# A change to a kernel

A Trainium2 kernel in Tile. Each change is traced through the code before it is run; then its result is given, and at the end why.

## The inputs

From the reference program:

~~~python
D_MODEL = 1024
BATCH = 1
SEQ = 256
DEPTH = 2
HEAD_DIM = 64
DIFF_W = (D_MODEL * 3 // 8)
DELTA_W = (D_MODEL * 3 // 8)
CONV_CH = D_MODEL - DIFF_W - DELTA_W
DIFF_HEADS = DIFF_W // HEAD_DIM
DIFF_DIM = HEAD_DIM // 2
DELTA_HEADS = DELTA_W // HEAD_DIM
CONV_WIDTH = 31
SHORT_CONV = 3
CHUNK = 64
Q_BLOCK = 128
D_FF = 4 * D_MODEL
IN_W = 2 * CONV_CH + 3 * DIFF_W + 4 * DELTA_W + 4 * DELTA_HEADS
NORM_EPS = 1e-6
GRID_W = 64
CTX_LEN = 256
N_MIXERS = 2
N_MLA_LAYERS = (DEPTH + N_MIXERS - 1) // N_MIXERS
N_POOL_LAYERS = DEPTH // N_MIXERS
MLA_HEADS = 8
QK_NOPE_DIM = 128
QK_ROPE_DIM = 64
V_HEAD_DIM = 128
Q_LORA_RANK = 384
KV_LORA_RANK = 256
MLA_IN_DIM = Q_LORA_RANK + KV_LORA_RANK + QK_ROPE_DIM
ROPE_THETA = 10000.0
POOL_WINDOWS = (2, 4, 8, 16)
N_POOL_GROUPS = 4
POOL_GROUP_DIM = D_MODEL // N_POOL_GROUPS
PEER_HEADS = 8
PEER_N_KEYS = 128
PEER_N_EXPERTS = PEER_N_KEYS * PEER_N_KEYS
PEER_QUERY_DIM = 256
PEER_HALF = PEER_QUERY_DIM // 2
PEER_TOPK = 16
def setup_inputs(seed=0):
    out = dict(first_inputs(seed))
    for name, value in second_inputs(seed + 1).items():
        if name != "x":
            out[name + "_2"] = value
    return out
def setup_inputs(seed=0):
    import zlib
    import numpy as np
    out = dict(_drawn_inputs(seed))
    spreads = {}
    factors = {'conv_ln_b': 4.242,
     'ctx_2': 8.0,
     'c_ctx_2': 6.676,
     'b_mod_2': 3.368,
     'mla_w_in_2': 2.962,
     'mla_q_norm_2': 8.0,
     'mla_kv_norm_2': 8.0,
     'mla_w_uq_2': 5.65,
     'mla_w_ukv_2': 2.893,
     'mla_w_o_2': 2.788,
     'pool_scale_2': 5.185}
    for name, (base, spread) in spreads.items():
        noise = np.random.default_rng([zlib.crc32(name.encode()), seed]).standard_normal(out[name].shape)
        drawn = base * np.exp(spread * noise) if base else spread * noise
        out[name] = jnp.asarray(drawn.astype(out[name].dtype))
    for name, factor in factors.items():
        out[name] = (out[name] * factor).astype(out[name].dtype)
    return out
~~~

## The kernel

This version passes the check below. Parts that the changes do not touch are left out, as marked.

~~~python
import math
from contextlib import ExitStack, contextmanager
import numpy as np
import concourse.bass as bass
import concourse.tile as tile
from concourse import mybir
F32 = mybir.dt.float32
FR = mybir.dt.float32r
BF = mybir.dt.bfloat16
I32 = mybir.dt.int32
U32 = mybir.dt.uint32
AF = mybir.ActivationFunctionType
OP = mybir.AluOpType
AX = mybir.AxisListType
PSUM = bass.MemoryType.PSUM
P = 128
NT = 2
D = 1024
KC = 8
SEQ = 256
H6 = 6
EPS = 1e-6
# ... lines 23 to 75 left out
    off, cols = {}, []
# ... lines 77 to 79 left out
        off[k] = (at, at + v.shape[1])
        at += v.shape[1]
        cols.append(v)
    return off, np.concatenate(cols, axis=1)
# ... lines 84 to 102 left out
    parts = [("pre_mix", feat(inp["pre_mix_w"][l])), ("pre_mlp", feat(inp["pre_mlp_w"][l])),
             ("cw", conv_taps(inp["conv_dw_w"][l])),
             ("cb", feat(inp["conv_dw_b"][l])), ("lnw", feat(inp["conv_ln_w"][l])), ("lnb", feat(inp["conv_ln_b"][l])),
             ("subln", np.concatenate([inp["diff_subln_w"][l]] * 2)[:, None]),
             ("dnw", np.concatenate([inp["delta_norm_w"][l]] * 2)[:, None]),
             ("gcw", np.ascontiguousarray(inp["delta_conv_w"][l].reshape(3, 9, P).transpose(2, 1, 0)).reshape(P, 27))]
# ... lines 109 to 132 left out
        lo, hi = np.clip(t - w // 2, 0, SEQ), np.clip(t + w // 2, 0, SEQ)
# ... lines 134 to 192 left out
def body(tc, I, out, taps=None, parts=("b1",)):
    nc = tc.nc
    V, S, G, T, Y = nc.vector, nc.scalar, nc.gpsimd, nc.tensor, nc.sync
    taps = taps or {}
    with ExitStack() as ctx:
        cst = ctx.enter_context(tc.tile_pool(name="cst", bufs=1))
        wst = ctx.enter_context(tc.tile_pool(name="wst", bufs=1))
# ... lines 200 to 202 left out
        def ps(shape, name, tag="mm"):
            if tag == "ab":
                tag = "aabb"[turn[0] % 4]
                turn[0] += 1
            return psp.tile(shape, F32, name=name, tag=tag, bufs=BANKS[tag], padded_shape=[P, 512] if len(shape) == 2 else None)
        def acc4(name):
            return [[ps([P, 512], f"{name}{b}{j}", tag="ab"[b]) for j in range(2)] for b in range(NT)]
        def flat(ap, off, dims):
            return bass.AP(tensor=ap.tensor, offset=ap.offset + off, ap=dims)
        def bcast_row(ap, off, n):
            return flat(ap, off, [[0, P], [1, n]])
# ... lines 214 to 216 left out
            tc.cur_priority = p
            yield
            tc.cur_priority = old
        mcol = cst.tile([P, 2, 48], F32, name="mcol")
# ... lines 221 to 243 stand in the diff
                T.matmul(out_ap, a(k), b(k), start=start and i == 0, stop=stop and i == len(seq) - 1)
        def rstd(pool, ss, n, eps, m, tag, scale=None):
            v = pool.tile([P, m], F32, name="rs_v", tag=tag + "v")
            sh = pool.tile([P, m], I32, name="rs_s", tag=tag + "s")
            yi = pool.tile([P, m], I32, name="rs_y", tag=tag + "y")
            u = pool.tile([P, m], F32, name="rs_u", tag=tag + "u")
            V.tensor_scalar(v, ss, RS_K / n if scale is None else scale, RS_K * eps, op0=OP.mult, op1=OP.add)
            V.tensor_scalar(sh, v.bitcast(I32), 1, None, op0=OP.logical_shift_right)
            V.tensor_scalar(yi, sh, -1.0, float(0x5F1FFFF9 - 2 ** 31), op0=OP.mult, op1=OP.add)
            y = yi.bitcast(F32)
            def sqv():
                if m == 1:
                    V.scalar_tensor_tensor(u, y, v, y, op0=OP.mult, op1=OP.mult)
                else:
                    V.tensor_tensor(u, y, y, OP.mult)
                    V.tensor_tensor(u, u, v, OP.mult)
            sqv()
            V.scalar_tensor_tensor(y, u, -RS_A, y, op0=OP.add, op1=OP.mult)
            sqv()
            V.scalar_tensor_tensor(u, u, -10.0 / 3.0 / RS_B ** 2, u, op0=OP.add, op1=OP.mult)
            V.scalar_tensor_tensor(y, u, 5.0 / RS_B ** 4, y, op0=OP.add, op1=OP.mult)
            return y
# ... lines 266 to 280 left out
        def norm_T(wvec, hT, later=None):
            with ExitStack() as nx:
                pool = later or nx.enter_context(tc.tile_pool(name="nrm", bufs=1))
                hH, hL = hT
                ss = pool.tile([P, NT], F32, name="ss")
                rs = []
                pts = [ps([P, 2, NT, P], "pt", tag="c" if k2 == 3 else "mm") for k2 in range(KC // 2)]
                dg = None if later else pool.tile([P, NT, P], F32, name="dg")
                def power(b):
                    junk = pool.tile([P, D], BF, name="junk", tag="junk", bufs=2)
                    S.activation(junk, xt[:, b, :], AF.Square, accum_out=ss[:, b:b + 1])
                    return rstd(pool, ss[:, b:b + 1], D, EPS, 1, f"nr{b}")
                for b in range(NT):
                    if not later:
                        V.tensor_scalar(dg[:, b, :], ident, power(b), None, op0=OP.mult)
                    for k in range(KC):
                        dst, src = pts[k // 2][:, k % 2, b, :], xt[:, b, k * P:(k + 1) * P]
                        if later:
                            T.transpose(dst, src, ident)
                        else:
                            T.matmul(dst, src, dg[:, b, :], start=True, stop=True)
                for k in range(KC):
                    src = pts[k // 2][:, k % 2].rearrange("p b t -> p (b t)")
                    S.activation(hH[:, k, :], src, AF.Copy, scale=wvec[:, k:k + 1])
                    V.scalar_tensor_tensor(hL[:, k, :], src, wvec[:, k:k + 1], hH[:, k, :].bitcast(F32),
                                           op0=OP.mult, op1=OP.subtract)
                if later:
                    for b in range(NT):
                        r = power(b)
                        r2 = pool.tile([P, 1], F32, name="r2", tag=f"r2{b}")
                        r4 = pool.tile([P, 1], F32, name="r4", tag=f"r4{b}")
                        V.tensor_tensor(r2, r, r, OP.mult)
# ... lines 313 to 320 stand in the diff
                    for k in range(KC):
                        T.transpose(pts[k // 2][:, k % 2, b, :], x[:, b, k * P:(k + 1) * P], ident)
                for k2 in range(KC // 2):
                    h = pool.tile([P, 2, SEQ], F32, name="hm", tag="hm", bufs=2)
                    for kk in range(2):
                        k = 2 * k2 + kk
                        src = pts[k2][:, kk].rearrange("p b t -> p (b t)")
                        S.activation(hH[:, k, :], src, AF.Identity, scale=A[:, k:k + 1], bias=B[:, k:k + 1])
                        V.tensor_scalar(h[:, kk, :], src, A[:, k:k + 1], B[:, k:k + 1], op0=OP.mult, op1=OP.add)
                    ks = slice(2 * k2, 2 * k2 + 2)
                    V.tensor_tensor(hL[:, ks, :], h, hH[:, ks, :].bitcast(F32), OP.subtract)
# ... lines 332 to 338 stand in the diff
                Y.dma_start(vec, I[f"vec{l}"])
                def W(k):
                    a, b = V1[k]
                    return vec[:, a:b]
                rowA = lp.tile([P, 152], F32, name="rowA")
                Y.dma_start(rowA, bcast_row(I[f"row{l}"], 2048, 152))
                yp = tc.alloc_tile_pool(name=f"yp{l}", bufs=1, side="right")
                yT = (yp.tile([P, KC, SEQ], FR, name="yH"), yp.tile([P, KC, SEQ], FR, name="yL"))
                mixer(l, W, rowA, yT)
                with tc.tile_pool(name=f"ro{l}", bufs=1) as rp:
# ... lines 349 to 394 stand in the diff
                for b in bs:
                    for j in range(2):
                        sl = slice(512 * j, 512 * j + 512)
                        ts = slice(P * b, P * b + P)
                        mm3(acc[b][j], lambda k: aT[0][:, k, ts], lambda k: aT[1][:, k, ts],
                            lambda k: wh[:, sl], lambda k: wl[:, sl], [k], k == 0, k == units - 1)
            return acc
        def resid(pool, l, aT, wname, units, pw, extra=None, rs=None):
            prow = pool.tile([P, D], F32, name="prow", tag="prow", bufs=1)
            Y.dma_start(prow, bcast_row(I[f"row{l}"], R1[pw][0], D))
            acc = tok_mm(aT, I[f"{wname}{l}"], units, extra)
            for b in range(NT):
                r2, r4 = rs[b] if rs else (1.0, None)
                ss = pool.tile([P, 2], F32, name="rss", tag="rss", bufs=2)
                t = pool.tile([P, D], F32, name="rt", tag="rt", bufs=2)
                for j in range(2):
                    sl = slice(512 * j, 512 * j + 512)
                    junk = pool.tile([P, 512], BF, name="rjunk", tag="rjunk", bufs=2)
                    S.activation(junk, acc[b][j], AF.Square, accum_out=ss[:, j:j + 1])
                    V.scalar_tensor_tensor(t[:, sl], acc[b][j], r2, prow[:, sl], op0=OP.mult, op1=OP.mult)
                s2 = pool.tile([P, 1], F32, name="rs2", tag="rs2", bufs=2)
                V.tensor_tensor(s2, ss[:, 0:1], ss[:, 1:2], OP.add)
                r = rstd(pool, s2, D, EPS, 1, f"rr{b}", scale=r4)
                for j in range(2):
                    sl = slice(512 * j, 512 * j + 512)
                    V.scalar_tensor_tensor(xt[:, b, sl], t[:, sl], r, xt[:, b, sl], op0=OP.mult, op1=OP.add)
        def mixer(l, W, rowA, yT):
            mp = tc.alloc_tile_pool(name=f"mp{l}", bufs=1)
            ac = tc.alloc_tile_pool(name=f"ac{l}", bufs=1, side="right")
            hp = tc.alloc_tile_pool(name=f"hp{l}", bufs=1, side="right")
            hH, hL = hp.tile([P, KC, SEQ], FR, name="hH"), hp.tile([P, KC, SEQ], FR, name="hL")
            norm_T(W("pre_mix"), (hH, hL))
            gp = tc.alloc_tile_pool(name=f"gp{l}", bufs=1, side="right")
# ... lines 428 to 505 left out
            sc = tc.alloc_tile_pool(name=f"sc{l}", bufs=1, side="right")
            mid["yv"] = sp.tile([P, 2, 24, 64], F32, name="yv")
            mid["wT"] = sp.tile([P, 2, 3, SEQ], F32, name="wT")
            with tc.tile_pool(name=f"sv{l}", bufs=1) as sv:
# ... lines 510 to 588 left out
                        sc = ps([P, SEQ], "sc", tag="b")
# ... lines 590 to 607 left out
                    aT = pool.tile([P, 2, P], F32, name="aT", tag="aT", bufs=2)
# ... lines 609 to 770 left out
            B = sc.tile([P, 2, 8, 3, 64], F32, name="B")
# ... lines 772 to 917 left out
        def mod_start(pool, i):
            n = 2 if i == 0 else 1
            rows = pool.tile([P, n, D], F32, name="crow")
            Y.dma_start(rows.rearrange("p a d -> p (a d)"), flat(I["cc"], 0, [[0, P], [1, n * D]]))
            S.activation(rows, rows, AF.Silu)
            return rows
        def mod_unit(pool, rows, i, n):
            w = pool.tile([P, D], F32, name="mdw", tag="mdw", bufs=3)
            Y.dma_start(w, flat(I[f"w_mod{i}"], n * P * D, [[D, P], [1, D]]))
            for who in range(2 if i == 0 and n < 16 else 1):
                junk = pool.tile([P, D], BF, name="mdj", tag="mdj", bufs=1)
                dst = mctx[:, n:n + 1] if who else mcol[:, i, n:n + 1]
                V.tensor_tensor_reduce(junk, w, rows[:, who, :], 1.0, 0.0, OP.mult, OP.add, dst)
        def mod_end(pool, i):
# ... lines 932 to 939 stand in the diff
            T.transpose(pt[:48, :], mcol[:, i, :], ident)
            mr = pool.tile([48, P], F32, name="mdr", tag="mdr", bufs=1)
            S.copy(mr, pt[:48, :])
            Y.dma_start(dm, mr)
        def mod_AB(pool, i, j, ln=None, ctx_=False):
            m = mctx if ctx_ else mcol[:, i, :]
            sh, sc = m[:, 24 * j:24 * j + 8], m[:, 24 * j + 8:24 * j + 16]
            A = pool.tile([P, 8], F32, name="mA", tag=f"mA{int(ctx_)}")
            if ln is None:
                V.tensor_scalar(A, sc, 1.0, None, op0=OP.add)
                return A, sh
            B = pool.tile([P, 8], F32, name="mB", tag="mB")
            c = 32 * ln[0] + 16 * ln[1]
            V.scalar_tensor_tensor(A, sc, 1.0, lnf[:, c:c + 8], op0=OP.add, op1=OP.mult)
            V.scalar_tensor_tensor(B, sc, 1.0, lnf[:, c + 8:c + 16], op0=OP.add, op1=OP.mult)
            V.tensor_tensor(B, B, sh, OP.add)
            return A, B
        def post_norm(pool, acc, i, j, nxt=None):
# ... lines 958 to 963 left out
            if nxt:
                A, B = mod_AB(pool, nxt[0], nxt[1], (i, j))
            xn = pool.tile([P, NT, D], F32, name="xn")
            for b in range(NT):
                st = pool.tile([P, 2, 6], F32, name="pst", tag="pst", bufs=2)
                mv = pool.tile([P, 2], F32, name="pmv", tag="pmv", bufs=2)
                for q in range(2):
                    sl = slice(512 * q, 512 * q + 512)
                    t = pool.tile([P, 512], F32, name="pnt", tag="pnt", bufs=2)
                    V.tensor_tensor(t, acc[b][q], gate[:, sl], OP.mult)
                    V.scalar_tensor_tensor(xt[:, b, sl], xt[:, b, sl], 4.0 ** 0.25, t, op0=OP.mult, op1=OP.add)
                    V.bn_stats(st[:, q, :], xt[:, b, sl])
                V.bn_aggr(mv, st)
                r = rstd(pool, mv[:, 1:2], 1.0, 1e-5, 1, f"pn{b}")
                V.tensor_scalar(xn[:, b, :], xt[:, b, :], mv[:, 0:1], r, op0=OP.subtract, op1=OP.mult)
            if nxt:
                mod_T(xn, A, B, nxt[2])
# ... lines 981 to 987 stand in the diff
                Y.dma_start(g5, I["mla_g"])
                rope = mp.tile([P, NT, 2, 32], F32, name="rope")
# ... lines 990 to 996 stand in the diff
                    cos = rope[:, b, 0, None, :].to_broadcast([P, nh, 32])
                    sin = rope[:, b, 1, None, :].to_broadcast([P, nh, 32])
                    t1 = pool.tile([P, 8, 32], F32, name="rt1", tag="rt1", bufs=2)[:, :nh]
                    t2 = pool.tile([P, 8, 32], F32, name="rt2", tag="rt2", bufs=2)[:, :nh]
                    V.tensor_tensor(t1, x1, cos, OP.mult)
                    V.tensor_tensor(t2, x2, sin, OP.mult)
                    V.tensor_tensor(dst[:, :, 0:32], t1, t2, OP.subtract)
# ... lines 1004 to 1018 stand in the diff
                            ts = slice(P * b, P * b + P)
                            for j, sl in ((0, slice(0, 384)), (1, slice(384, 704))):
# ... lines 1021 to 1074 stand in the diff
                        wh = wh[:, :n].rearrange("p (k c) -> p k c", k=3)
                        wl = wl[:, :n].rearrange("p (k c) -> p k c", k=3)
                        for b in range(NT):
                            ts = slice(P * b, P * b + P)
# ... lines 1079 to 1085 stand in the diff
                        wl = wl[:, :n].rearrange("p (k c) -> p k c", k=3)
                        pt = ps([P, 2, SEQ], "pqn")
                        for i in range(2):
# ... lines 1089 to 1130 stand in the diff
                            pe = ap_.tile([P, 512], F32, name="mpe", tag="mpe", bufs=2)
                            z = ap_.tile([P, 1], F32, name="mz", tag="mz", bufs=3)
                            S.activation(pe, sc, AF.Exp, scale=scale, bias=nm, accum_out=z)
                            V.reciprocal(z, z)
                            V.tensor_scalar(pe, pe, z, None, op0=OP.mult)
                            pt = ps([P, 4, P], "ppT")
                            for kb in range(4):
                                T.transpose(pt[:, kb, :], pe[:, P * kb:P * kb + P], ident)
                            S.copy(pT[:, :, ts], pt)
# ... lines 1140 to 1147 stand in the diff
        def pool_mix(ip, hxT, hT):
            with ExitStack() as mx:
                mp = mx.enter_context(tc.tile_pool(name="pm", bufs=1))
                psc = mp.tile([P, 8], F32, name="psc")
                Y.dma_start(psc, I["pool_scale"])
                bands = mp.tile([P, 4, NT, SEQ], F32, name="bands")
                Y.dma_start(bands.rearrange("p g b t -> p (g b t)"), I["bands"])
                zt = mp.tile([P, NT, D], F32, name="zt")
                acc = tok_mm(hxT, I["pool_w_in"], 8)
                ip.release()
                for b in range(NT):
                    for j in range(2):
                        (S.copy if j else V.tensor_copy)(zt[:, b, 512 * j:512 * j + 512], acc[b][j])
                pT = [mp.tile([P, 8, SEQ], FR, name=f"plT{n}") for n in "HL"]
                yT = [mp.tile([P, 8, SEQ], FR, name=f"pyT{n}") for n in "HL"]
# ... lines 1163 to 1169 left out
                for g in range(4):
                    wh, wl = wunit(I["pool_w_grp"], g * P * n, n)
# ... lines 1172 to 1183 left out
                with tc.tile_pool(name="pmo", bufs=1) as op_:
                    post_norm(op_, acc, 1, 0, (1, 1, hT))
        UH = 14
        def peer(i, up, hT, nxt):
# ... lines 1188 to 1194 left out
            tk = tc.alloc_tile_pool(name=f"tk{i}", bufs=1, side="right")
# ... lines 1196 to 1262 left out
                sq = tk.tile([P, 2, P], F32, name="fsq", tag="fsq", bufs=1)
# ... lines 1264 to 1291 left out
            with tc.tile_pool(name=f"gp{i}", bufs=1, side="right") as gp:
# ... lines 1293 to 1323 left out
            with tc.tile_pool(name=f"vp{i}", bufs=1, side="right") as vp:
# ... lines 1325 to 1328 left out
                for e2, bs in [(e, (0, 1)) for e in range(P - 2)] + [(e, (b,)) for b in range(NT) for e in (P - 2, P - 1)]:
                    if e2 not in ws:
                        raw = wst.tile([P, WMAX], F32, name="wraw", tag="wraw", bufs=4)
# ... lines 1332 to 1335 left out
                        if e2 % 2 == 0:
                            wH = vp.tile([P, 2, SEQ], FR, name="wH", tag="wH", bufs=2)
                            wL = vp.tile([P, 2, SEQ], FR, name="wL", tag="wL", bufs=2)
                            src = Sg[:, e2:e2 + 2, :]
                            S.copy(wH, src)
                            V.tensor_tensor(wL, src, wH.bitcast(F32), OP.subtract)
                    vh, vl = ws[e2]
                    for b in bs:
                        ts = slice(P * b, P * b + P)
                        for j in range(2):
                            sl = slice(512 * j, 512 * j + 512)
                            mm3(acc[b][j], lambda k: wH[:, e2 % 2, ts], lambda k: wL[:, e2 % 2, ts],
                                lambda k: vh[:, sl], lambda k: vl[:, sl], [0], e2 == 0, e2 == P - 1)
                if rows is not None:
                    mod_end(vp, 1)
            sgp.release()
            pp.release()
            if nxt is not None:
# ... lines 1354 to 1370 stand in the diff
                return (1, 0, hx["t"])
            peer(0, up, hT, mk)
            tap("xb0", xt)
            if "peer1" in parts:
                hx["p"].release()
                hx["u"].release()
                return
            pool_mix(hx["p"], hx["t"], hx["h"])
            tap("xa1", xt)
            peer(1, hx["u"], hx["h"], None)
        if "b1" in parts:
            b1p = tc.alloc_tile_pool(name="b1p", bufs=1)
            cs = b1p.tile([P, C_ARR.shape[1] - P], F32, name="cs")
            Y.dma_start(cs, I["consts"][:, P:])
            def C(k):
                a, b = C_OFF[k]
                return cs[:, a - P:b - P]
            oh16 = b1p.tile([P, 16, P], FR, name="oh16")
            G.dma_start(oh16.rearrange("p m c -> p (m c)"), I["oh16"])
            ndist = b1p.tile([P, NT, SEQ], BF, name="ndist")
# ... lines 1391 to 1397 stand in the diff
        Y.dma_start(out.rearrange("(b p) d -> p b d", p=P), xt)
def kernel(**inputs):
    import concourse.bacc as _bacc
    from concourse.bass_utils import run_bass_kernel_spmd as _run
# ... lines 1402 to 1407 left out
    out = nc.dram_tensor("out_0", (SEQ, D), F32, kind="ExternalOutput").ap()
    with tile.TileContext(nc, schedule_with_timeline_sim=True) as tc:
        body(tc, aps, out, parts=("b1", "b2"))
    r = _run(nc, [arrays], core_ids=[0])
    return r.results[0]["out_0"].reshape(1, SEQ, D)
~~~

## The check

Each version is built for the chip and then run in the instruction-level simulator with its race detector on. The run must end, and the outputs must be finite and agree with the reference within bounds. A version can fail by a data race, a semaphore race, a deadlock, NaN or inf, wrong values, a read of memory that it has not written, or a refusal by the build. The simulator fills memory that was never written with NaN and refuses most reads of bytes that still belong to an earlier tile. Tile gives a tile its slot at its first write; tiles of one tag take their slots in the order in which the code first writes them, while other ready work may be reordered; a deadlock over slots is found when the kernel is built.

## Change 1, to the kernel above

~~~diff
--- before.py
+++ after.py
@@ -221,23 +221,25 @@
         mctx = cst.tile([P, 16], F32, name="mctx")
         lnf = cst.tile([P, 64], F32, name="lnf")
         Y.dma_start(lnf, I["lnf"])
+        bcol0 = cst.tile([P, 16], F32, name="bcol0")
+        Y.dma_start(bcol0, I["b_mod"][:, 0:16])
         ident = cst.tile([P, P], F32, name="ident")
         Y.dma_start(ident, I["consts"][:, 0:P])
         xt = cst.tile([P, NT, D], F32, name="xt")
         Y.dma_start(xt, I["x"].rearrange("(b p) d -> p b d", p=P))
         WMAX = 4 * TOK_W
-        def load_w(ap, off, n, name="wraw"):
+        def load_w(ap, off, n, stride=None):
             raw = wst.tile([P, WMAX], F32, name="wraw", tag="wraw", bufs=4)
-            Y.dma_start(raw[:, :n], flat(ap, off, [[n, P], [1, n]]))
+            Y.dma_start(raw[:, :n], flat(ap, off, [[stride or n, P], [1, n]]))
             return raw
-        def split_w(raw, n):
-            h = wst.tile([P, WMAX], FR, name="wh", tag="wh", bufs=3)
-            lo = wst.tile([P, WMAX], FR, name="wl", tag="wl", bufs=2)
+        def split_w(raw, n, pool=None, bufs=0):
+            h = (pool or wst).tile([P, WMAX], FR, name="wh", tag="wh", bufs=bufs if pool else 3)
+            lo = (pool or wst).tile([P, WMAX], FR, name="wl", tag="wl", bufs=bufs if pool else 2)
             S.copy(h[:, :n], raw[:, :n])
             V.tensor_tensor(lo[:, :n], raw[:, :n], h[:, :n].bitcast(F32), OP.subtract)
             return h, lo
-        def wunit(ap, off, n):
-            return split_w(load_w(ap, off, n), n)
+        def wunit(ap, off, n, pool=None, bufs=0):
+            return split_w(load_w(ap, off, n), n, pool, bufs)
         def mm3(out_ap, lh, ll, rh, rl, ks, start, stop):
             seq = [(lh, rh, k) for k in ks] + [(lh, rl, k) for k in ks] + [(ll, rh, k) for k in ks]
             for i, (a, b, k) in enumerate(seq):
@@ -313,8 +315,9 @@
                         V.scalar_tensor_tensor(r4, r2, RS_K / D, r2, op0=OP.mult, op1=OP.mult)
                         rs.append((r2, r4))
                 return rs
-        def mod_T(x, A, B, hT):
-            with tc.tile_pool(name="mdt", bufs=1) as pool:
+        def mod_T(x, A, B, hT, pool=None):
+            with ExitStack() as mx:
+                pool = pool or mx.enter_context(tc.tile_pool(name="mdt", bufs=1))
                 hH, hL = hT
                 pts = [ps([P, 2, NT, P], "pt", tag="c" if k2 == 3 else "mm") for k2 in range(KC // 2)]
                 for b in range(NT):
@@ -332,7 +335,7 @@
         def tap(name, src):
             if name in taps:
                 Y.dma_start(taps[name], src)
-        def block1(l):
+        def block1(l, early=None):
             with ExitStack() as lx:
                 lp = lx.enter_context(tc.tile_pool(name=f"lp{l}", bufs=1))
                 vec = lp.tile([P, I[f"vec{l}"].shape[1]], F32, name="vec")
@@ -349,46 +352,55 @@
                     resid(rp, l, yT, "w_out", KC, "post_mix")
                 yp.release()
                 tap(f"xm{l}", xt)
-                with ExitStack() as mx:
-                    fp = mx.enter_context(tc.tile_pool(name=f"fp{l}", bufs=1))
-                    hT = (fp.tile([P, KC, SEQ], FR, name="hH"), fp.tile([P, KC, SEQ], FR, name="hL"))
-                    rs = norm_T(W("pre_mlp"), hT, fp)
-                    gH = fp.tile([P, 32, SEQ], FR, name="gH")
-                    gL = fp.tile([P, 32, SEQ], FR, name="gL")
-                    n = KC * P
-                    rows = mod_start(fp, 0) if "b2" in parts else None
-                    todo = list(range(16)) if l == 0 else list(range(16, 48))
-                    def extra():
-                        if rows is not None and todo:
-                            mod_unit(fp, rows, 0, todo.pop(0))
-                    for u in range(16):
-                        if l == 1 or u % 2:
-                            extra()
-                        pt = ps([P, 2, SEQ], "pf")
-                        for i in range(2):
-                            wh, wl = wunit(I[f"ff1{l}"], (2 * u + i) * P * n, n)
-                            wh = wh[:, :n].rearrange("p (k c) -> p k c", k=KC)
-                            wl = wl[:, :n].rearrange("p (k c) -> p k c", k=KC)
-                            mm3(pt[:, i, :], lambda k: wh[:, k, :], lambda k: wl[:, k, :],
-                                lambda k: hT[0][:, k, :], lambda k: hT[1][:, k, :], range(KC), True, True)
-                        r = fp.tile([P, 2, SEQ], F32, name="fr", tag="fr", bufs=2)
-                        sq = fp.tile([P, 2, SEQ], F32, name="fsq", tag="fsq", bufs=2)
-                        S.activation(r, pt, AF.Relu)
-                        G.tensor_tensor(sq, r, r, OP.mult)
-                        S.copy(gH[:, 2 * u:2 * u + 2, :], sq)
-                        V.tensor_tensor(gL[:, 2 * u:2 * u + 2, :], sq, gH[:, 2 * u:2 * u + 2, :].bitcast(F32), OP.subtract)
-                    resid(fp, l, (gH, gL), "ff2", 32, "post_mlp",
-                          lambda k: extra() if k % (2 if l else 4) == 1 else None, rs)
-                    if l == 1 and rows is not None:
-                        mod_end(fp, 0)
+                fp = tc.alloc_tile_pool(name=f"fp{l}", bufs=1)
+                fh = tc.alloc_tile_pool(name=f"fh{l}", bufs=1, side="right")
+                hT = (fh.tile([P, KC, SEQ], FR, name="hH"), fh.tile([P, KC, SEQ], FR, name="hL"))
+                rs = norm_T(W("pre_mlp"), hT, fp)
+                gH = fp.tile([P, 32, SEQ], FR, name="gH")
+                gL = fp.tile([P, 32, SEQ], FR, name="gL")
+                n = KC * P
+                rows = mod_start(fp, 0) if "b2" in parts else None
+                todo = list(range(16)) if l == 0 else list(range(16, 48))
+                def extra():
+                    if rows is not None and todo:
+                        mod_unit(fp, rows, 0, todo.pop(0))
+                for u in range(16):
+                    if l == 1 or u % 2:
+                        extra()
+                    pt = ps([P, 2, SEQ], "pf")
+                    for i in range(2):
+                        wh, wl = wunit(I[f"ff1{l}"], (2 * u + i) * P * n, n)
+                        wh = wh[:, :n].rearrange("p (k c) -> p k c", k=KC)
+                        wl = wl[:, :n].rearrange("p (k c) -> p k c", k=KC)
+                        mm3(pt[:, i, :], lambda k: wh[:, k, :], lambda k: wl[:, k, :],
+                            lambda k: hT[0][:, k, :], lambda k: hT[1][:, k, :], range(KC), True, True)
+                    r = fp.tile([P, 2, SEQ], F32, name="fr", tag="fr", bufs=2)
+                    sq = fp.tile([P, 2, SEQ], F32, name="fsq", tag="fsq", bufs=2)
+                    S.activation(r, pt, AF.Relu)
+                    G.tensor_tensor(sq, r, r, OP.mult)
+                    S.copy(gH[:, 2 * u:2 * u + 2, :], sq)
+                    V.tensor_tensor(gL[:, 2 * u:2 * u + 2, :], sq, gH[:, 2 * u:2 * u + 2, :].bitcast(F32), OP.subtract)
+                fh.release()
+                if l == 0 and rows is not None:
+                    V.tensor_tensor(mctx, mctx, bcol0, OP.add)
+                def during(k):
+                    if k % (2 if l else 4) == 1:
+                        extra()
+                    if k == 16 and early:
+                        early()
+                resid(fp, l, (gH, gL), "ff2", 32, "post_mlp", during, rs)
+                if l == 1 and rows is not None:
+                    mod_end(fp, 0)
+                fp.release()
                 tap(f"x{l}", xt)
-        def tok_mm(aT, wap, units, extra=None):
+        def tok_mm(aT, wap, units, extra=None, deep=2, pool=None):
             acc = acc4("acc")
-            order = [(k, (0, 1)) for k in range(units - 2)] + [(k, (b,)) for b in range(NT) for k in (units - 2, units - 1)]
+            order = [(k, (0, 1)) for k in range(units - deep)]
+            order += [(k, (b,)) for b in range(NT) for k in range(units - deep, units)]
             ws = {}
             for k, bs in order:
                 if k not in ws:
-                    ws[k] = wunit(wap, k * P * D, D)
+                    ws[k] = wunit(wap, k * P * D, D, pool if units - deep <= k < units - 2 else None, deep - 2)
                     if extra:
                         extra(k)
                 wh, wl = ws[k]
@@ -932,8 +944,6 @@
             bcol = pool.tile([P, 48], F32, name="bcol")
             Y.dma_start(bcol, I["b_mod"][:, 48 * i:48 * i + 48])
             V.tensor_tensor(mcol[:, i, :], mcol[:, i, :], bcol, OP.add)
-            if i == 0:
-                V.tensor_tensor(mctx, mctx, bcol[:, 0:16], OP.add)
             dm = tc.dram_tile([48, P], F32, name=f"mods{i}")
             mods[i] = dm
             pt = ps([P, P], "pmc")
@@ -981,7 +991,7 @@
             for b in range(NT):
                 V.tensor_tensor(xt[:, b, :], xn[:, b, :], lng, OP.mult)
                 (G if nxt else V).tensor_tensor(xt[:, b, :], xt[:, b, :], lnb, OP.add)
-        def mla(hT):
+        def mla(hT, hcT):
             with ExitStack() as mx:
                 mp = mx.enter_context(tc.tile_pool(name="mla", bufs=1))
                 g5 = mp.tile([P, 5], F32, name="g5")
@@ -990,7 +1000,9 @@
                 Y.dma_start(rope.rearrange("p b a c -> p (b a c)"), I["rope"])
                 cqT = [mp.tile([P, 3, SEQ], FR, name=f"cqT{n}") for n in "HL"]
                 ckT = [mp.tile([P, 2, 2 * SEQ], FR, name=f"ckT{n}") for n in "HL"]
-                krT = mp.tile([P, 2 * SEQ], F32, name="krT")
+                krT = [mp.tile([P, 2 * SEQ], FR, name=f"krT{n}") for n in "HL"]
+                knT = [mp.tile([P, 8, 2 * SEQ], FR, name=f"knT{n}") for n in "HL"]
+                vt = mp.tile([P, 4, D], F32, name="vt")
                 oT = [mp.tile([P, 8, SEQ], FR, name=f"oT{n}") for n in "HL"]
                 def rot(pool, dst, src, b, nh):
                     x1, x2 = src[:, :, 0:32], src[:, :, 32:64]
@@ -1004,15 +1016,77 @@
                     V.tensor_tensor(t1, x1, sin, OP.mult)
                     V.tensor_tensor(t2, x2, cos, OP.mult)
                     V.tensor_tensor(dst[:, :, 32:64], t1, t2, OP.add)
+                def both(dst, src, scale=None):
+                    if scale is None:
+                        S.copy(dst[0], src)
+                        V.tensor_tensor(dst[1], src, dst[0].bitcast(F32), OP.subtract)
+                    else:
+                        S.activation(dst[0], src, AF.Copy, scale=scale)
+                        V.scalar_tensor_tensor(dst[1], src, scale, dst[0].bitcast(F32), op0=OP.mult, op1=OP.subtract)
+                def kv_side(pool, zs, part, tag):
+                    ck = pool.tile([P, NT, 256], F32, name="ck", tag=f"ck{part}")
+                    kr = pool.tile([P, NT, 2, 64], F32, name="kr", tag=f"kr{part}")
+                    ss = pool.tile([P, NT], F32, name="kss", tag=f"kss{part}")
+                    for b in range(NT):
+                        junk = pool.tile([P, 256], BF, name="kjunk", tag="kjunk", bufs=2)
+                        S.activation(junk, zs[b][:, :256], AF.Square, accum_out=ss[:, b:b + 1])
+                    r = rstd(pool, ss, 256.0, EPS, NT, f"mk{part}")
+                    for b in range(NT):
+                        V.tensor_scalar(ck[:, b, :], zs[b][:, :256], r[:, b:b + 1], None, op0=OP.mult)
+                        if part:
+                            S.copy(kr[:, b, 0, :], zs[b][:, 256:320])
+                        else:
+                            kr0 = pool.tile([P, 1, 64], F32, name="kr0", tag="krx", bufs=2)
+                            S.copy(kr0[:, 0, :], zs[b][:, 256:320])
+                            rot(pool, kr[:, b, 0:1, :], kr0, b, 1)
+                        S.copy(kr[:, b, 1, :], kr[:, b, 0, :])
+                    cs_ = slice(SEQ * part, SEQ * part + SEQ)
+                    for c in range(2):
+                        pt = ps([P, NT, P], "pck", tag=tag)
+                        for b in range(NT):
+                            T.transpose(pt[:, b, :], ck[:, b, P * c:P * c + P], ident)
+                        both([t[:, c, cs_] for t in ckT], pt.rearrange("p b t -> p (b t)"), g5[:, 3 + c:4 + c])
+                    pt = ps([P, NT, P], "pkr", tag=tag)
+                    for b in range(NT):
+                        T.transpose(pt[:, b, :], kr[:, b].rearrange("p a c -> p (a c)"), ident)
+                    both([t[:, cs_] for t in krT], pt.rearrange("p b t -> p (b t)"))
+                def kv_up(part, tag):
+                    n = 2 * 512
+                    cs_ = slice(SEQ * part, SEQ * part + SEQ)
+                    for u in range(2):
+                        wh, wl = wunit(I["mla_w_uk"], u * P * n, n)
+                        wh = wh[:, :n].rearrange("p (k c) -> p k c", k=2)
+                        wl = wl[:, :n].rearrange("p (k c) -> p k c", k=2)
+                        for i in range(2):
+                            pt = ps([P, 2, SEQ], "pkn", tag=tag)
+                            for e in range(2):
+                                sl = slice(P * (2 * i + e), P * (2 * i + e) + P)
+                                mm3(pt[:, e, :], lambda k: wh[:, k, sl], lambda k: wl[:, k, sl],
+                                    lambda k: ckT[0][:, k, cs_], lambda k: ckT[1][:, k, cs_], range(2), True, True)
+                            h = 4 * u + 2 * i
+                            both([t[:, h:h + 2, cs_] for t in knT], pt)
+                    for u in range(2):
+                        wh, wl = wunit(I["mla_w_uv"], u * P * n, n)
+                        wh = wh[:, :n].rearrange("p (k c) -> p k c", k=2)
+                        wl = wl[:, :n].rearrange("p (k c) -> p k c", k=2)
+                        for b in range(NT):
+                            ts = slice(SEQ * part + P * b, SEQ * part + P * b + P)
+                            pt = ps([P, 512], "pvt", tag=tag)
+                            mm3(pt, lambda k: ckT[0][:, k, ts], lambda k: ckT[1][:, k, ts],
+                                lambda k: wh[:, k, :], lambda k: wl[:, k, :], range(2), True, True)
+                            (S.copy if b else V.tensor_copy)(vt[:, 2 * part + b, 512 * u:512 * u + 512], pt)
                 with tc.tile_pool(name="mla_in", bufs=1) as ip:
+                    zc = [ps([P, 512], f"zc{b}") for b in range(NT)]
+                    for k in range(KC):
+                        wh, wl = split_w(load_w(I["mla_w_in"], k * P * 704 + 384, 320, 704), 320)
+                        for b in range(NT):
+                            ts = slice(P * b, P * b + P)
+                            mm3(zc[b][:, :320], lambda k: hcT[0][:, k, ts], lambda k: hcT[1][:, k, ts],
+                                lambda k: wh[:, :320], lambda k: wl[:, :320], [k], k == 0, k == KC - 1)
                     hxT = [ip.tile([P, KC, SEQ], FR, name=f"hx{n}") for n in "HL"]
-                    hcT = [ip.tile([P, KC, SEQ], FR, name=f"hc{n}") for n in "HL"]
-                    ctx_t = ip.tile([P, NT, D], F32, name="ctx_t")
-                    Y.dma_start(ctx_t, I["ctx"].rearrange("(b p) d -> p b d", p=P))
-                    mod_T(ctx_t, *mod_AB(ip, 0, 0, ctx_=True), hcT)
                     mod_T(xt, *mod_AB(ip, 0, 0), hxT)
+                    kv_side(ip, zc, 1, "c")
                     acc = acc4("z")
-                    accc = [ps([P, 512], f"zc{b}") for b in range(NT)]
                     for k in range(KC):
                         wh, wl = wunit(I["mla_w_in"], k * P * 704, 704)
                         for b in range(NT):
@@ -1021,54 +1095,25 @@
                                 w = sl.stop - sl.start
                                 mm3(acc[b][j][:, :w], lambda k: hxT[0][:, k, ts], lambda k: hxT[1][:, k, ts],
                                     lambda k: wh[:, sl], lambda k: wl[:, sl], [k], k == 0, k == KC - 1)
-                            mm3(accc[b][:, :320], lambda k: hcT[0][:, k, ts], lambda k: hcT[1][:, k, ts],
-                                lambda k: wh[:, 384:704], lambda k: wl[:, 384:704], [k], k == 0, k == KC - 1)
+                    kv_up(1, "mm")
                     cq = ip.tile([P, NT, 384], F32, name="cq")
-                    ck = ip.tile([P, 4, 256], F32, name="ck")
-                    kr = ip.tile([P, 4, 2, 64], F32, name="kr")
-                    kr0 = ip.tile([P, 2, 64], F32, name="kr0")
-                    ss = ip.tile([P, 6], F32, name="mss")
+                    ss = ip.tile([P, NT], F32, name="mss")
                     junk = ip.tile([P, 384], BF, name="mjunk")
                     for b in range(NT):
                         S.activation(junk, acc[b][0][:, :384], AF.Square, accum_out=ss[:, b:b + 1])
-                        S.activation(junk[:, :256], acc[b][1][:, :256], AF.Square, accum_out=ss[:, 2 + b:3 + b])
-                        S.activation(junk[:, :256], accc[b][:, :256], AF.Square, accum_out=ss[:, 4 + b:5 + b])
-                    r1 = rstd(ip, ss[:, 0:2], 384.0, EPS, 2, "m1")
-                    r2 = rstd(ip, ss[:, 2:6], 256.0, EPS, 4, "m2")
+                    r1 = rstd(ip, ss, 384.0, EPS, NT, "m1")
                     for b in range(NT):
                         V.tensor_scalar(cq[:, b, :], acc[b][0][:, :384], r1[:, b:b + 1], None, op0=OP.mult)
-                        V.tensor_scalar(ck[:, b, :], acc[b][1][:, :256], r2[:, b:b + 1], None, op0=OP.mult)
-                        V.tensor_scalar(ck[:, 2 + b, :], accc[b][:, :256], r2[:, 2 + b:3 + b], None, op0=OP.mult)
-                        S.copy(kr0[:, b, :], acc[b][1][:, 256:320])
-                        rot(ip, kr[:, b, 0:1, :], kr0[:, b:b + 1, :], b, 1)
-                        S.copy(kr[:, 2 + b, 0, :], accc[b][:, 256:320])
-                    V.tensor_copy(kr[:, :, 1, :], kr[:, :, 0, :])
                     for c in range(3):
-                        pt = ps([P, NT, P], "pcq")
+                        pt = ps([P, NT, P], "pcq", tag="c")
                         for b in range(NT):
                             T.transpose(pt[:, b, :], cq[:, b, P * c:P * c + P], ident)
-                        src = pt.rearrange("p b t -> p (b t)")
-                        S.activation(cqT[0][:, c, :], src, AF.Copy, scale=g5[:, c:c + 1])
-                        V.scalar_tensor_tensor(cqT[1][:, c, :], src, g5[:, c:c + 1], cqT[0][:, c, :].bitcast(F32),
-                                               op0=OP.mult, op1=OP.subtract)
-                    for c in range(2):
-                        pt = ps([P, 4, P], "pck")
-                        for b in range(4):
-                            T.transpose(pt[:, b, :], ck[:, b, P * c:P * c + P], ident)
-                        src = pt.rearrange("p b t -> p (b t)")
-                        S.activation(ckT[0][:, c, :], src, AF.Copy, scale=g5[:, 3 + c:4 + c])
-                        V.scalar_tensor_tensor(ckT[1][:, c, :], src, g5[:, 3 + c:4 + c], ckT[0][:, c, :].bitcast(F32),
-                                               op0=OP.mult, op1=OP.subtract)
-                    pt = ps([P, 4, P], "pkr")
-                    for b in range(4):
-                        T.transpose(pt[:, b, :], kr[:, b].rearrange("p a c -> p (a c)"), ident)
-                    S.copy(krT, pt.rearrange("p b t -> p (b t)"))
+                        both([t[:, c, :] for t in cqT], pt.rearrange("p b t -> p (b t)"), g5[:, c:c + 1])
+                    kv_side(ip, [acc[b][1] for b in range(NT)], 0, "ab")
                 with tc.tile_pool(name="mla_at", bufs=1) as ap_:
-                    qnT = ap_.tile([P, 8, SEQ], F32, name="qnT")
-                    qr = ap_.tile([P, NT, 8, 64], F32, name="qr")
-                    qrT = ap_.tile([P, 4, SEQ], F32, name="qrT")
-                    knT = ap_.tile([P, 8, 2 * SEQ], F32, name="knT")
-                    vt = ap_.tile([P, 4, D], F32, name="vt")
+                    qnT = [ap_.tile([P, 8, SEQ], FR, name=f"qnT{n}") for n in "HL"]
+                    qs = ap_.tile([P, NT, 8, 2, 64], FR, name="qs")
+                    qrT = ap_.tile([P, 8, SEQ], FR, name="qrT")
                     n = 3 * 256
                     for u in range(2):
                         wh, wl = wunit(I["mla_w_uqr"], u * P * n, n)
@@ -1079,7 +1124,9 @@
                             pt = ps([P, 256], "pqr")
                             mm3(pt, lambda k: cqT[0][:, k, ts], lambda k: cqT[1][:, k, ts],
                                 lambda k: wh[:, k, :], lambda k: wl[:, k, :], range(3), True, True)
-                            rot(ap_, qr[:, b, 4 * u:4 * u + 4, :], pt.rearrange("p (h c) -> p h c", h=4), b, 4)
+                            qr = ap_.tile([P, 4, 64], F32, name="qr", tag="qr", bufs=2)
+                            rot(ap_, qr, pt.rearrange("p (h c) -> p h c", h=4), b, 4)
+                            both([qs[:, b, 4 * u:4 * u + 4, a, :] for a in range(2)], qr)
                     for u in range(4):
                         wh, wl = wunit(I["mla_w_uqn"], u * P * n, n)
                         wh = wh[:, :n].rearrange("p (k c) -> p k c", k=3)
@@ -1089,42 +1136,25 @@
                             sl = slice(P * i, P * i + P)
                             mm3(pt[:, i, :], lambda k: wh[:, k, sl], lambda k: wl[:, k, sl],
                                 lambda k: cqT[0][:, k, :], lambda k: cqT[1][:, k, :], range(3), True, True)
-                        S.copy(qnT[:, 2 * u:2 * u + 2, :], pt)
+                        both([t[:, 2 * u:2 * u + 2, :] for t in qnT], pt)
                     for c in range(4):
-                        pt = ps([P, NT, P], "pqrT")
-                        for b in range(NT):
-                            T.transpose(pt[:, b, :], qr[:, b, 2 * c:2 * c + 2, :].rearrange("p h e -> p (h e)"), ident)
-                        S.copy(qrT[:, c, :], pt.rearrange("p b t -> p (b t)"))
-                    n = 2 * 512
-                    for u in range(2):
-                        wh, wl = wunit(I["mla_w_uk"], u * P * n, n)
-                        wh = wh[:, :n].rearrange("p (k c) -> p k c", k=2)
-                        wl = wl[:, :n].rearrange("p (k c) -> p k c", k=2)
-                        for i in range(4):
-                            sl = slice(P * i, P * i + P)
-                            pt = ps([P, 2 * SEQ], "pkn")
-                            mm3(pt, lambda k: wh[:, k, sl], lambda k: wl[:, k, sl],
-                                lambda k: ckT[0][:, k, :], lambda k: ckT[1][:, k, :], range(2), True, True)
-                            S.copy(knT[:, 4 * u + i, :], pt)
-                    for u in range(2):
-                        wh, wl = wunit(I["mla_w_uv"], u * P * n, n)
-                        wh = wh[:, :n].rearrange("p (k c) -> p k c", k=2)
-                        wl = wl[:, :n].rearrange("p (k c) -> p k c", k=2)
-                        for b in range(4):
-                            ts = slice(P * b, P * b + P)
-                            pt = ps([P, 512], "pvt")
-                            mm3(pt, lambda k: ckT[0][:, k, ts], lambda k: ckT[1][:, k, ts],
-                                lambda k: wh[:, k, :], lambda k: wl[:, k, :], range(2), True, True)
-                            V.tensor_copy(vt[:, b, 512 * u:512 * u + 512], pt)
+                        pt = ps([P, 2, NT, P], "pqrT")
+                        for e in range(2):
+                            for b in range(NT):
+                                T.transpose(pt[:, e, b, :], qs[:, b, 2 * c + e].bitcast(F32).rearrange("p a e -> p (a e)"), ident)
+                        S.copy(qrT[:, 2 * c:2 * c + 2, :], pt.rearrange("p e b t -> p e (b t)"))
+                    kv_up(0, "mm")
                     scale = 192 ** -0.5
                     for h in range(8):
                         pT = ap_.tile([P, 4, SEQ], F32, name="pT", tag="pT", bufs=2)
-                        r0 = 64 * (h % 2)
                         for b in range(NT):
                             ts = slice(P * b, P * b + P)
                             sc = ps([P, 512], "msc", tag="ab")
-                            T.matmul(sc, qnT[:, h, ts], knT[:, h, :], start=True, stop=False)
-                            T.matmul(sc, qrT[r0:r0 + 64, h // 2, ts], krT[r0:r0 + 64, :], start=False, stop=True)
+                            T.matmul(sc, qnT[0][:, h, ts], knT[0][:, h, :], start=True, stop=False)
+                            T.matmul(sc, qnT[0][:, h, ts], knT[1][:, h, :], start=False, stop=False)
+                            T.matmul(sc, qnT[1][:, h, ts], knT[0][:, h, :], start=False, stop=False)
+                            T.matmul(sc, qrT[:, h, ts], krT[0], start=False, stop=False)
+                            T.matmul(sc, qrT[0:64, h, ts], krT[1][0:64, :], start=False, stop=True)
                             nm = ap_.tile([P, 1], F32, name="mnm", tag="mnm", bufs=3)
                             V.tensor_reduce(nm, sc, axis=AX.X, op=OP.max, negate=True)
                             V.tensor_scalar(nm, nm, scale, None, op0=OP.mult)
@@ -1140,8 +1170,7 @@
                         po = ps([P, SEQ], "pmo")
                         for kb in range(4):
                             T.matmul(po, vt[:, kb, P * h:P * h + P], pT[:, kb, :], start=kb == 0, stop=kb == 3)
-                        S.copy(oT[0][:, h, :], po)
-                        V.tensor_tensor(oT[1][:, h, :], po, oT[0][:, h, :].bitcast(F32), OP.subtract)
+                        both([t[:, h, :] for t in oT], po)
                 with tc.tile_pool(name="mla_o", bufs=1) as op_:
                     acc = tok_mm(oT, I["mla_w_o"], 8)
                     post_norm(op_, acc, 0, 0, (0, 1, hT))
@@ -1354,17 +1383,25 @@
                 nxt = nxt()
             with tc.tile_pool(name=f"po{i}", bufs=1) as op_:
                 post_norm(op_, acc, i, 1, nxt)
+        hx = {}
+        def hpool(name):
+            p = tc.alloc_tile_pool(name=name, bufs=1, side="right")
+            return p, [p.tile([P, KC, SEQ], FR, name=f"{name}{n}") for n in "HL"]
+        def early_ctx():
+            hx["u0"] = up = tc.alloc_tile_pool(name="up0", bufs=1, side="right")
+            hx["hc"] = [up.tile([P, KC, SEQ], FR, name=f"hc{n}", tag=f"up{n}") for n in "HL"]
+            with tc.tile_pool(name="ctxp", bufs=1, side="right") as cp:
+                ctx_t = cp.tile([P, NT, D], F32, name="ctx_t")
+                Y.dma_start(ctx_t, I["ctx"].rearrange("(b p) d -> p b d", p=P))
+                mod_T(ctx_t, *mod_AB(cp, 0, 0, ctx_=True), hx["hc"], cp)
         def block2():
-            def hpool(name):
-                p = tc.alloc_tile_pool(name=name, bufs=1, side="right")
-                return p, [p.tile([P, KC, SEQ], FR, name=f"{name}{n}") for n in "HL"]
-            up, hT = hpool("up0")
-            mla(hT)
+            up = hx["u0"]
+            hT = [up.tile([P, KC, SEQ], FR, name=f"up0{n}", tag=f"up{n}") for n in "HL"]
+            mla(hT, hx["hc"])
             tap("xa0", xt)
             if "nopeer" in parts:
                 up.release()
                 return
-            hx = {}
             def mk():
                 hx["u"], hx["h"] = hpool("up1")
                 hx["p"], hx["t"] = hpool("pmx")
@@ -1391,7 +1428,7 @@
             G.dma_start(ndist.rearrange("p b c -> p (b c)"), I["ndist"])
             block1(0)
             if "b1one" not in parts:
-                block1(1)
+                block1(1, early_ctx if "b2" in parts else None)
             b1p.release()
         if "b2" in parts:
             block2()
~~~

### Trace

1. Hunks in order.
- H1: new `bcol0` [128,16] in `cst`; `load_w` gains `stride`; `split_w`/`wunit` gain `pool`, `bufs`.
- H2: `mod_T` takes an outer pool.
- H3/H4: `block1(l, early)`; `fp` is allocated and released by hand, `hT` moves to the right-side pool `fh`; `mctx += bcol0` at l == 0; `early()` runs at ff2 unit 16; `tok_mm` gains `deep=2`, `pool=None`.
- H5: the `mctx` bias add leaves `mod_end`.
- H6-H8: `mla(hT, hcT)`; `krT`, `knT` become FR H/L pairs in `mp`, `vt` moves to `mp`; new `both`, `kv_side`, `kv_up`; `zc` (tag mm) is computed first.
- H9-H12: `pcq` goes to tag c, `kv_side(...,0,"ab")`; `qs`, `qnT` pair, `qrT` [128,8,256]; five score matmuls.
- H13/H14: `early_ctx`; `hc*` and `up0*` share tags upH/upL, bufs 1.

2. `mctx`: is every column written before the moved add? The writer is `mod_unit`: `dst = mctx[:, n:n + 1] if who else mcol[:, i, n:n + 1]`, with `who` = 1 only for `i == 0 and n < 16`. At l == 0 `todo` is 0..15. In the ff1 loop, `if l == 1 or u % 2: extra()` fires at u = 1, 3, …, 15, which is 8 calls: u=1 pops 0, u=7 pops 3, u=15 pops 7. After the loop, columns 0..7 of `mctx` are written.

3. The remaining units come from `during(k)` inside `resid`: `k % 4 == 1` at l == 0 gives k = 1, 5, …, 29, again 8 calls, popping 8..15. `extra(k)` runs once per k under `if k not in ws`. These calls are traced after `fh.release()` and after `V.tensor_tensor(mctx, mctx, bcol0, OP.add)`, because that line stands before `resid(...)`.

4. The add covers all 16 columns of `mctx = cst.tile([P, 16], ...)`. Columns 8..15 have no earlier writer in the printed lines: the tile is declared with no memset, and the only other write, in `mod_end`, is removed by H5. The add is the earlier access in program order, so the writes of units 8..15 are ordered after it as write-after-read and write-after-write. The add therefore reads 128 × 8 fp32 values that the kernel has not written, on every schedule. In the old code the add ran in `mod_end(fp, 0)` at l == 1, after all 48 units.

5. What becomes of those values? The add writes NaN + bias into columns 8..15. Each later `V.tensor_tensor_reduce(junk, w, rows[:, who, :], 1.0, 0.0, OP.mult, OP.add, dst)` has the initial value 0.0. It is the first writer of these columns in the passing code, so it overwrites rather than accumulates. The NaN is replaced, and the bias goes with it. In `mod_AB(..., ctx_=True)`, `sh = m[:, 0:8]` keeps its bias while `sc = m[:, 8:16]` lacks it, so `A = sc + 1` is off by `b_mod[:, 8:16]`, an input scaled by 3.368. `hc`, `zc` and the context keys and values are then finite but wrong. The context forms half of the 512 keys in each softmax.

6. Which report comes first? `cst` is the first pool and `mctx` lives in it for the whole kernel. The bytes of columns 8..15 are unwritten under that name, and the read occurs in layer 0 of block 1, well before any output is compared. The statement of the check lists a read of unwritten memory as a failure of its own. If the read were only filled with NaN and let through, step 5 leaves wrong values at the end.

7. `load_w` with stride: offset `k * P * 704 + 384`, 320 columns, row step 704. At k = 7, p = 127 the end is 7·90112 + 384 + 127·704 + 320 = 720896 = 8·128·704, exactly the tensor's end. It selects the old columns 384:704.

8. `tok_mm` defaults: `range(units - 2, units)` equals the old pair, and `units - 2 <= k < units - 2` is never true, so `pool` is None and bufs stay 3 and 2. The order is unchanged.

9. Right-side pools: `fh` is released before `resid`; `up0` is allocated at k = 16 and `ctxp` opens and closes above it. `fp` and `b1p` are on the left. Space at that point: `fh` returns 2 × 8 KiB. `up0` takes 16 KiB, and `ctxp` takes 8 KiB plus `hm` 2 × 2 KiB, so the peak rises by about 12 KiB. `TOK_W` and the width of `C_ARR` are left out, so no total can be formed. In `mla_in`, `mp` grows by `knT` 32 KiB, `vt` 16 KiB and 2 KiB of `krT`, while `hcT` moves to `up0` and `ctx_t` is gone; the same limit on summing holds.

10. PSUM during `early_ctx`: `acc` holds tags a and b (2 + 2 banks). `mod_T` takes three mm tiles and one c tile, and ff1's `pf` tiles were consumed before. `BANKS` is left out; three mm tiles live together already in `norm_T`, and 4 + 3 + 1 = 8 banks.

11. PSUM in `mla_in`: `zc` holds two mm slots, then `mod_T` asks for three more. Does this cycle? `pts[0]` gets the third slot, and `pts[1]` needs either `pts[0]` or a `zc` released. The trace writes `pts[1]` before reading `pts[0]`, but that read needs only transposes of its own tile: b=0, k=0,1 and b=1, k=0,1, which are ready work that Tile may reorder. First writes in tag order are `pts[0]`, `pts[1]`, `pts[2]`, and `pts[0]` can finish and be released without `pts[1]`. `zc` is read by `kv_side`, which uses tag c; `pck` waits for `pts[3]`, which depends on no mm tile, and the `zc` reads come before `pck` anyway. No cycle is forced.

12. `kv_side(ip, [acc[b][1] ...], 0, "ab")` rotates a, a, b if `turn[0] % 4` is 0 there. `acc[0][0]` is freed after `cq`, and `acc[0][1]`, `acc[1][1]` after `ck` and `kr0` are formed; none of those reads depends on `pck`. The slots free in time.

13. Tags upH/upL with bufs 1: `up0H` is first written by `mod_T` in `post_norm`, and the last reads of `hc` are the `zc` matmuls at the start of `mla`. The release precedes the write.

14. Rope scores: `qs[:, b, h]` is [H, L] over 128 columns, so `qrT` rows 0:64 hold qH and 64:128 hold qL. `krT` rows hold the key twice through `S.copy(kr[:, b, 1, :], kr[:, b, 0, :])`. Matmul 4 gives qH·kH + qL·kH, and matmul 5 gives qH·kL. Both operands start at partition 0. `knT[:, h:h+2, cs_]` for h = 0, 2, 4, 6 and `vt[:, 2 * part + b]` cover both parts before attention. The transposes read `qs` bitcast to F32; how the builder treats that view is not printed.

15. Weighing. Steps 2 to 4 show a read of `mctx[:, 8:16]` before any write, on every schedule, early in block 1. The lost bias of step 5 is equally certain but shows only at the final comparison. A refusal for space or slots (steps 9, 11) would come earlier but is only possible. The forecast is a failure at `V.tensor_tensor(mctx, mctx, bcol0, OP.add)` as a read of unwritten memory, with wrong values as the next most likely report.

Verdict before the run: it reads memory that it has not written, or goes out of bounds (chance of passing: 3 in 100).

### Result

The version read memory that it had not written, or went out of bounds.

~~~text
RuntimeError: Attempt to read data for sbuf tensor mctx_65 (id: 7) accessed memory that's partially uninitialized
~~~

## Trying a fix

Steps 2 to 4 found this fault: `mctx_65` is `mctx`, and columns 8 to 15 are its uninitialized part when `bcol0` is added. The add must follow layer 0's `resid`, after units 8 to 15, yet precede layer 1's `early()`.

~~~diff
--- before.py
+++ after.py
@@ -382,6 +382,4 @@
                     V.tensor_tensor(gL[:, 2 * u:2 * u + 2, :], sq, gH[:, 2 * u:2 * u + 2, :].bitcast(F32), OP.subtract)
                 fh.release()
-                if l == 0 and rows is not None:
-                    V.tensor_tensor(mctx, mctx, bcol0, OP.add)
                 def during(k):
                     if k % (2 if l else 4) == 1:
@@ -390,4 +388,6 @@
                         early()
                 resid(fp, l, (gH, gL), "ff2", 32, "post_mlp", during, rs)
+                if l == 0 and rows is not None:
+                    V.tensor_tensor(mctx, mctx, bcol0, OP.add)
                 if l == 1 and rows is not None:
                     mod_end(fp, 0)
~~~

All 16 columns are now written before the add: 8 in the ff1 loop and 8 at k = 1, 5, ..., 29 of ff2. The bias is therefore both defined and kept, and `early_ctx` in layer 1 reads it afterwards. The patch adds no tile. The remaining risk is a second fault in the reshaped `mla`, which the early stop would have hidden; the printed lines show none. Chance of passing: 85 in 100.

The patched version passed the check.

The run confirms that no unwritten read remains and the outputs agree with the reference; the patched version was not run on a chip. The patch cures the fault and gives up no part of the change. The cause says the add "must follow layer 0's `resid`", but it need only follow the unit popped at k = 29, inside `resid`. Another place is `early_ctx`, before its `mod_AB` call.

## Why change 1 failed

The rule comes from the code and the check: a read like that of this add may cover only bytes already written, so such an update of a whole tile has to stand after the last of the writes that fill it.

What protected these lines before the change was the old place of the add, in `mod_end(fp, 0)` at l == 1, after every unit.

A chip would be harmed too (not run): the later reduces overwrite the added bias, so `sc` loses it.

The trace in hindsight. Steps 2 to 4 decided it, and they hold.

The result settles step 6: the unwritten read is reported rather than let through as NaN. The runs also settle the space and slot questions of steps 9 to 11, since the failing version was built and ran as far as the add, and the patched version keeps those lines and passes.

Steps 9, 10 and 11 rested on left-out lines (`TOK_W`, `BANKS`, with three mm slots assumed). Step 12's rotation a, a, b assumed the unprinted value of `turn`; the pass shows that the slots free in time, not which rotation occurred. Step 5 inferred that the reduce overwrites.

One clause of step 11 is false: that `pts[3]` depends on no mm tile. Its reads also fill a tile of tag `hm`, whose tiles take their slots in the order in which the code first writes them, so the `h` of `k2 == 3` comes after the `h` of `k2 == 1`, which is formed from `pts[1]`, an mm tile. The step's conclusion stands on its other reason: the reads of `zc` do not need `pck`, so they can free the mm slots.

The lost bias of step 5 was never seen in a run; the patched version does not have it, since its add follows all 16 writes.

To carry over. When an in-place update of a whole tile is moved earlier and the tile is filled a column at a time from a work list, count the calls traced before the new position, leaving out those that a callback makes inside a later loop.
